# Reordering of the weight-tile loads and of the hi/lo weight splits at the start of the input projection

A Trainium2 kernel in raw Bass, reviewed for correctness before it was run.

## The reference

~~~python
import math
import jax, jax.numpy as jnp
from jax import lax
import numpy as np
D_MODEL = 1024
BATCH = 1
SEQ = 2048
DEPTH = 1
DEC_BATCH = 8
DEC_SEQ = 4
PAST_LEN = 2048
PAGE_SIZE = 128
W_GROUP = D_MODEL // 4
D_MIX = 4 * W_GROUP
N_HEADS = 4
HEAD_DIM = W_GROUP // N_HEADS
N_IN_COLS = 9 * W_GROUP
CONV_A = 4
CONV_B = 3
RGLRU_C = 8.0
POOL_WINDOWS = (2, 4, 8, 16)
POOL_BUF = max(POOL_WINDOWS) - 1
POOL_GROUP = W_GROUP // len(POOL_WINDOWS)
D_FF = 4 * D_MODEL
Q_BLOCK = 128
SB_BIAS_INIT = -7.0
ALPHA = (2.0 * DEPTH) ** 0.25
BETA = (8.0 * DEPTH) ** -0.25
LN_EPS = 1e-5
kernel_name = "hybrid_parallel_heads_decode_step"
def layer_norm(x, g, b):
    xf = x.astype(jnp.float32)
    mu = jnp.mean(xf, -1, keepdims=True)
    var = jnp.mean(jnp.square(xf - mu), -1, keepdims=True)
    return ((xf - mu) * lax.rsqrt(var + LN_EPS) * g + b).astype(x.dtype)
def causal_conv(u, buf, w):
    width = w.shape[0]
    T = u.shape[1]
    ext = jnp.concatenate([buf.astype(u.dtype), u], axis=1)
    y = sum(w[j] * ext[:, j:j + T] for j in range(width))
    return y, ext[:, -(width - 1):]
def rglru(xc, h0, wa, ba, wx, bx, lam):
    B, T, _ = xc.shape
    xh = xc.reshape(B, T, N_HEADS, HEAD_DIM)
    r = jax.nn.sigmoid(jnp.einsum('bthi,hij->bthj', xh, wa).reshape(B, T, W_GROUP) + ba)
    i = jax.nn.sigmoid(jnp.einsum('bthi,hij->bthj', xh, wx).reshape(B, T, W_GROUP) + bx)
    log_a = -RGLRU_C * r.astype(jnp.float32) * jax.nn.softplus(-lam.astype(jnp.float32))
    a = jnp.exp(log_a)
    b = jnp.sqrt(-jnp.expm1(2.0 * log_a)) * (i * xc).astype(jnp.float32)
    def combine(c1, c2):
        a1, b1 = c1
        a2, b2 = c2
        return a1 * a2, a2 * b1 + b2
    a_cum, b_cum = lax.associative_scan(combine, (a, b), axis=1)
    h = a_cum * h0.astype(jnp.float32)[:, None, :] + b_cum
    return h.astype(xc.dtype), h[:, -1].astype(xc.dtype)
def pool_mixer(p, buf, p0, w_pool, scale):
    B, T, _ = p.shape
    ext = jnp.concatenate([buf.astype(p.dtype), p], axis=1)
    extf = ext.astype(jnp.float32)
    cs = jnp.concatenate([jnp.zeros_like(extf[:, :1]), jnp.cumsum(extf, axis=1)], axis=1)
    upper = cs[:, POOL_BUF + 1:]
    pos = p0 + jnp.arange(T)
    outs = []
    for g, w in enumerate(POOL_WINDOWS):
        sl = slice(g * POOL_GROUP, (g + 1) * POOL_GROUP)
        lower = cs[:, POOL_BUF + 1 - w:POOL_BUF + 1 - w + T, sl]
        cnt = jnp.minimum(w, pos + 1).astype(jnp.float32)[None, :, None]
        outs.append((upper[..., sl] - lower) / cnt)
    pooled = jnp.concatenate(outs, axis=-1)
    d = (pooled - p.astype(jnp.float32)).astype(p.dtype).reshape(B, T, len(POOL_WINDOWS), POOL_GROUP)
    y = jnp.einsum('btgi,gij->btgj', d, w_pool).reshape(B, T, W_GROUP) * scale
    return y, ext[:, -POOL_BUF:]
def sb_block(q, k, v, q_start, sb_bias):
    Tq, Tk = q.shape[1], k.shape[1]
    z = jnp.einsum('bqhd,bkhd->bhqk', q.astype(jnp.float32), k.astype(jnp.float32)) * (HEAD_DIM ** -0.5)
    z = z + sb_bias.astype(jnp.float32)[None, :, None, None]
    qpos = q_start + jnp.arange(Tq)
    kpos = jnp.arange(Tk)
    mask = kpos[None, :] < qpos[:, None]
    l = jnp.where(mask, jax.nn.log_sigmoid(-z), 0.0)
    later = jnp.flip(jnp.cumsum(jnp.flip(l, -1), -1), -1) - l
    w = jnp.where(mask, jnp.exp(jax.nn.log_sigmoid(z) + later), 0.0)
    return jnp.einsum('bhqk,bkhd->bqhd', w, v.astype(jnp.float32)).astype(q.dtype)
def stick_breaking(q, k_all, v_all, p0, sb_bias):
    T = q.shape[1]
    outs = []
    for qs in range(0, T, Q_BLOCK):
        qe = min(T, qs + Q_BLOCK)
        outs.append(sb_block(q[:, qs:qe], k_all[:, :p0 + qe], v_all[:, :p0 + qe], p0 + qs, sb_bias))
    return jnp.concatenate(outs, axis=1)
def mixer_layer(x, past_k, past_v, h0, buf_a, buf_b, buf_p, p0,
                w_in, conv_a_w, conv_a_b, lru_wa, lru_ba, lru_wx, lru_bx, lru_lambda,
                conv_b_w, sb_bias, pool_w, pool_scale, w_out):
    B, T, _ = x.shape
    proj = x @ w_in
    xa, ga, xb, gb, gc, q, k, v, xp = jnp.split(proj, 9, axis=-1)
    xc, new_buf_a = causal_conv(xa, buf_a, conv_a_w)
    xc = xc + conv_a_b
    ha, new_h = rglru(xc, h0, lru_wa, lru_ba, lru_wx, lru_bx, lru_lambda)
    ya = ha * jax.nn.gelu(ga)
    uc, new_buf_b = causal_conv(gc * xb, buf_b, conv_b_w)
    yb = gb * uc
    qh = q.reshape(B, T, N_HEADS, HEAD_DIM)
    kh = k.reshape(B, T, N_HEADS, HEAD_DIM)
    vh = v.reshape(B, T, N_HEADS, HEAD_DIM)
    if past_k is None:
        k_all, v_all = kh, vh
    else:
        k_all = jnp.concatenate([past_k.astype(kh.dtype), kh], axis=1)
        v_all = jnp.concatenate([past_v.astype(vh.dtype), vh], axis=1)
    yc = stick_breaking(qh, k_all, v_all, p0, sb_bias).reshape(B, T, W_GROUP)
    yd, new_buf_p = pool_mixer(xp, buf_p, p0, pool_w, pool_scale)
    out = jnp.concatenate([ya, yb, yc, yd], axis=-1) @ w_out
    return out, (kh, vh, new_h, new_buf_a, new_buf_b, new_buf_p)
def sq_relu_mlp(x, w1, w2):
    return jnp.square(jax.nn.relu(x @ w1)) @ w2
def trunk(x, p0, cache_k, cache_v, page_table, states, weights):
    (ln_in_g, ln_in_b, w_in, conv_a_w, conv_a_b, lru_wa, lru_ba, lru_wx, lru_bx, lru_lambda,
     conv_b_w, sb_bias, pool_w, pool_scale, w_out, ln1_g, ln1_b, w_ff1, w_ff2, ln2_g, ln2_b) = weights
    h_s, a_s, b_s, p_s = states
    x = layer_norm(x, ln_in_g, ln_in_b)
    new = []
    for l in range(DEPTH):
        if page_table is None:
            pk = pv = None
        else:
            nb, npg = page_table.shape
            pk = cache_k[l][page_table].reshape(nb, npg * PAGE_SIZE, N_HEADS, HEAD_DIM)
            pv = cache_v[l][page_table].reshape(nb, npg * PAGE_SIZE, N_HEADS, HEAD_DIM)
        mix, st = mixer_layer(x, pk, pv, h_s[l], a_s[l], b_s[l], p_s[l], p0,
                              w_in[l], conv_a_w[l], conv_a_b[l], lru_wa[l], lru_ba[l], lru_wx[l],
                              lru_bx[l], lru_lambda[l], conv_b_w[l], sb_bias[l], pool_w[l], pool_scale[l],
                              w_out[l])
        x = layer_norm(ALPHA * x + mix, ln1_g[l], ln1_b[l])
        x = layer_norm(ALPHA * x + sq_relu_mlp(x, w_ff1[l], w_ff2[l]), ln2_g[l], ln2_b[l])
        new.append(st)
    stacked = [jnp.stack([s[j] for s in new]) for j in range(6)]
    return x, stacked
def setup_inputs(seed: int = 0) -> dict:
    key = jax.random.key(seed)
    ks = iter(jax.random.split(key, 48))
    def nrm(shape, s):
        return jax.random.normal(next(ks), shape, jnp.float32) * s
    n_pages = PAST_LEN // PAGE_SIZE
    n_pool = (DEC_BATCH * n_pages * 5) // 4
    page_table = jax.random.permutation(next(ks), n_pool)[:DEC_BATCH * n_pages]
    page_table = page_table.reshape(DEC_BATCH, n_pages).astype(jnp.int32)
    u = jax.random.uniform(next(ks), (DEPTH, W_GROUP), jnp.float32, 0.9, 0.999)
    lru_lambda = jnp.log(u) - jnp.log1p(-u)
    return {
        "x_prompt": nrm((BATCH, SEQ, D_MODEL), 1.0),
        "x_sample": nrm((DEC_BATCH, DEC_SEQ, D_MODEL), 1.0),
        "cache_k": nrm((DEPTH, n_pool, PAGE_SIZE, N_HEADS, HEAD_DIM), 1.0),
        "cache_v": nrm((DEPTH, n_pool, PAGE_SIZE, N_HEADS, HEAD_DIM), 1.0),
        "state_rglru_h": nrm((DEPTH, DEC_BATCH, W_GROUP), 0.5),
        "state_conv_a": nrm((DEPTH, DEC_BATCH, CONV_A - 1, W_GROUP), 1.0),
        "state_conv_b": nrm((DEPTH, DEC_BATCH, CONV_B - 1, W_GROUP), 1.0),
        "state_pool": nrm((DEPTH, DEC_BATCH, POOL_BUF, W_GROUP), 1.0),
        "page_table": page_table,
        "ln_in_g": 1.0 + nrm((D_MODEL,), 0.02),
        "ln_in_b": nrm((D_MODEL,), 0.02),
        "w_in": nrm((DEPTH, D_MODEL, N_IN_COLS), D_MODEL ** -0.5),
        "conv_a_w": nrm((DEPTH, CONV_A, W_GROUP), CONV_A ** -0.5),
        "conv_a_b": nrm((DEPTH, W_GROUP), 0.01),
        "lru_wa": nrm((DEPTH, N_HEADS, HEAD_DIM, HEAD_DIM), HEAD_DIM ** -0.5),
        "lru_ba": nrm((DEPTH, W_GROUP), 0.01),
        "lru_wx": nrm((DEPTH, N_HEADS, HEAD_DIM, HEAD_DIM), HEAD_DIM ** -0.5),
        "lru_bx": nrm((DEPTH, W_GROUP), 0.01),
        "lru_lambda": lru_lambda,
        "conv_b_w": nrm((DEPTH, CONV_B, W_GROUP), CONV_B ** -0.5),
        "sb_bias": SB_BIAS_INIT + nrm((DEPTH, N_HEADS), 0.1),
        "pool_w": nrm((DEPTH, len(POOL_WINDOWS), POOL_GROUP, POOL_GROUP), POOL_GROUP ** -0.5),
        "pool_scale": 1.0 + nrm((DEPTH, W_GROUP), 0.02),
        "w_out": nrm((DEPTH, D_MIX, D_MODEL), BETA * D_MIX ** -0.5),
        "ln1_g": 1.0 + nrm((DEPTH, D_MODEL), 0.02),
        "ln1_b": nrm((DEPTH, D_MODEL), 0.02),
        "w_ff1": nrm((DEPTH, D_MODEL, D_FF), BETA * D_MODEL ** -0.5),
        "w_ff2": nrm((DEPTH, D_FF, D_MODEL), BETA * D_FF ** -0.5),
        "ln2_g": 1.0 + nrm((DEPTH, D_MODEL), 0.02),
        "ln2_b": nrm((DEPTH, D_MODEL), 0.02),
    }
def reference(x_prompt, x_sample, cache_k, cache_v, state_rglru_h, state_conv_a, state_conv_b, state_pool,
              page_table, ln_in_g, ln_in_b, w_in, conv_a_w, conv_a_b, lru_wa, lru_ba, lru_wx, lru_bx,
              lru_lambda, conv_b_w, sb_bias, pool_w, pool_scale, w_out, ln1_g, ln1_b, w_ff1, w_ff2, ln2_g, ln2_b):
    weights = (ln_in_g, ln_in_b, w_in, conv_a_w, conv_a_b, lru_wa, lru_ba, lru_wx, lru_bx, lru_lambda,
               conv_b_w, sb_bias, pool_w, pool_scale, w_out, ln1_g, ln1_b, w_ff1, w_ff2, ln2_g, ln2_b)
    B = x_prompt.shape[0]
    dt = x_prompt.dtype
    prompt_states = (jnp.zeros((DEPTH, B, W_GROUP), dt),
                     jnp.zeros((DEPTH, B, CONV_A - 1, W_GROUP), dt),
                     jnp.zeros((DEPTH, B, CONV_B - 1, W_GROUP), dt),
                     jnp.zeros((DEPTH, B, POOL_BUF, W_GROUP), dt))
    y_prompt, sp = trunk(x_prompt, 0, None, None, None, prompt_states, weights)
    sample_states = (state_rglru_h, state_conv_a, state_conv_b, state_pool)
    past_len = page_table.shape[1] * PAGE_SIZE
    y_sample, ss = trunk(x_sample, past_len, cache_k, cache_v, page_table, sample_states, weights)
    return (y_prompt, y_sample, sp[0], sp[1], ss[0], ss[1], sp[2], ss[2], sp[3], ss[3], sp[4], ss[4], sp[5], ss[5])
_drawn_inputs = setup_inputs
def setup_inputs(seed=0):
    import zlib
    import numpy as np
    out = dict(_drawn_inputs(seed))
    spreads = {}
    factors = {'cache_k': 6.439,
     'cache_v': 5.132,
     'lru_ba': 22.691,
     'lru_bx': 8.0,
     'sb_bias': 8.0,
     'pool_scale': 27.862,
     'ln1_g': 7.765,
     'ln1_b': 7.541,
     'ln2_g': 7.448,
     'ln2_b': 7.98}
    for name, (base, spread) in spreads.items():
        noise = np.random.default_rng([zlib.crc32(name.encode()), seed]).standard_normal(out[name].shape)
        drawn = base * np.exp(spread * noise) if base else spread * noise
        out[name] = __import__('jax').numpy.asarray(drawn.astype(out[name].dtype))
    for name, factor in factors.items():
        out[name] = (out[name] * factor).astype(out[name].dtype)
    return out
~~~

## The kernel before

This version deadlocked:

~~~text
DeadlockException: Deadlock detected!
simulate(): machine quiescent with 40 timeline(s) still parked — deadlock:
  core 0 I-19613: parked on SemWait { wait: SyncWait { sync_type: semaphore, id: 107, ant_name: Some("x1_stored"), wait_mode: sem_ge_imm, wait_value: Some(16), wait_reg: None }, receive_overhead_ns: 4 }
  core 0 I-24888: parked on SemWait { wait: SyncWait { sync_type: semaphore, id: 107, ant_name: Some("x1_stored"), wait_mode: sem_ge_imm, wait_value: Some(16), wait_reg: None }, receive_overhead_ns: 11 }
  core 0 I-29042: parked on SemWait { wait: SyncWait { sync_type: semaphore, id: 117, ant_name: Some("stage_stored0"), wait_mode: sem_ge_imm, wait_value: Some(368), wait_reg: None }, receive_overhead_ns: 8 }
  core 0 I-4039: parked on DeviceAcquire { device: Engine { engine: PE, component: WAIT_STAGE }, role: OTHER, parts: DeviceParts { mask: 65535, mode: 0 } }
  core 0 I-4039: parked on SemWait { wait: SyncWait { sync_type: semaphore, id: 114, ant_name: Some("x_lo_made"), wait_mode: sem_ge_imm, wait_value: Some(5), wait_reg: None }, receive_overhead_ns: 29 }
  core 0 I-4040: parked on DeviceAcquire { device: Engine { engine: PE, component: WAIT_STAGE }, role: OTHER, parts: DeviceParts { mask: 65535, mode: 0 } }
  core 0 I-4041: parked on DeviceAcquire { device: Engine { engine: PE, component: WAIT_STAGE }, role: OTHER, parts: DeviceParts { mask: 65535, mode: 0 } }
[cut]
~~~

Parts that the change does not touch are left out, as marked.

~~~python
from contextlib import ExitStack, contextmanager
import numpy as np
import concourse.bass as bass
from concourse import mybir
F32 = mybir.dt.float32
F32R = mybir.dt.float32r
I32 = mybir.dt.int32
ACT = mybir.ActivationFunctionType
ALU = mybir.AluOpType
P = 128
D = 1024
KT = D // P
SEQ = 2048
DECB, DECT = 8, 4
SMP = DECB * DECT
TOK = SEQ + SMP
BLK = 416
NB = TOK // BLK
ROW = 104
NR = BLK // ROW
NC_IN = 18
FT = 32
HF = FT // 2
NN = 8
D1 = 4
PRO = KT + NN
SA_, SB_ = 0, HF - NN
SC_ = SB_ + HF
SD_ = SC_ + HF
SE_ = SD_ + D1
SD2 = SE_ + KT
SN_ = SD2 + HF - D1
STEPS = SN_ + NN
LAST = STEPS - KT - NN
TOTAL = PRO + (NB - 1) * STEPS + LAST
HD = 64
NH = 4
PAGE = 128
NPG = 16
PAST = NPG * PAGE
RING = 4
QT = SEQ // P
AHEAD = 2
ZB = 3
CHW = 512
ALPHA = 2.0 ** 0.25
EPS = 1e-5
RC = 8.0
BUFA, BUFB, BUFP = 3, 2, 15
WINDOWS = (2, 4, 8, 16)
FAR = -1e30
XA, GA, XB, GB, GC, Q, K, V, XP = range(9)
ORDER = [(g, c) for g in (XA, GA, XB, GC, GB, XP, K, V, Q) for c in (0, 1)]
AT = {gc: n for n, gc in enumerate(ORDER)}
K0 = AT[K, 0]
PCW, PCB, PBA, PBX, PLAM, PBW, PSC, PINV, NPV = 0, 4, 5, 6, 7, 8, 11, 12, 13
SO_H, SO_A, SO_B, SO_P = 0, 1 + DECB, 1 + DECB + BUFA * (1 + DECB), 1 + DECB + (BUFA + BUFB) * (1 + DECB)
SO_N = (1 + DECB) * (1 + BUFA + BUFB + BUFP)
NATB = NR * NB
XFB = NB * KT // 2
CONST_ALL = 16 * 18
# ... lines 62 to 95 left out
STEPS_B = FT + FT + KT
N_STEPS = KT + NB * STEPS_B - KT
CH = SEQ // CHW
SETS = [(c, h, a) for c in range(CH) for h in range(NH) for a in range(c, -1, -1)]
N_SETS, N_UNITS = len(SETS), 4 * len(SETS)
FIRST = [SETS.index((c, h, c)) for c in range(CH) for h in range(NH)]
FINAL = [SETS.index((c, h, 0)) for c in range(CH) for h in range(NH)]
ALONE = 20
SLOTS = N_UNITS + 4
SHARE = (50, 50, SLOTS - ALONE - 100)
SLOT_AT = {}
# ... lines 107 to 109 left out
KORD = (0, 1, 2, 3, 6, 7, 4, 5)
NEED = (4, 8, 12, 16, 16)
GRP = 4
P_STEPS = [(p, b) for b in range(NB) for p in range(GRP)] + [(p, b) for p in range(GRP, NC_IN) for b in range(NB)]
N_P = len(P_STEPS)
STG = 4
STORES = [16 * len(range(u, N_P, STG)) for u in range(STG)]
# ... lines 117 to 124 left out
def build(nc, x_all, w_all, pvec, lnp, rows2, gates_a, gates_x, poolw, sbh, sbr, masks, ident_d, ck, cv, ptab,
          st_h, st_a, st_b, st_p, y_out, kv_out, so_out):
    ctx = ExitStack()
    with ctx:
        def sb(name, shape, dt=F32, stack=ctx):
            return stack.enter_context(nc.sbuf_tensor(name, shape, dt))
        def sem(name):
            return ctx.enter_context(nc.semaphore(name))
        proj_d = nc.dram_tensor("proj_scratch", (NC_IN, P, TOK), F32, kind="Internal").ap()
        x1_d = nc.dram_tensor("x1_scratch", (KT, P, TOK), F32, kind="Internal").ap()
        y_d = nc.dram_tensor("mixed_scratch", (KT, P, TOK), F32, kind="Internal").ap()
        vn_d = nc.dram_tensor("vnew_scratch", (SMP, 2 * P), F32, kind="Internal").ap()
        wts_d = nc.dram_tensor("sample_weights_scratch", (P, NPG * P), F32, kind="Internal").ap()
        wtn_d = nc.dram_tensor("new_weights_scratch", (DECT, P), F32, kind="Internal").ap()
        PS = ctx.enter_context(nc.psum_tensor("PS", [P, 8, 512], F32))
# ... lines 140 to 185 left out
        with ExitStack() as e2:
            wtS = sb("wtS", [P, NPG, P], F32, e2)
            wtN = sb("wtN", [DECT, P], F32, e2)
            MW = SEQ + BUFP + DECB * (BUFP + DECT)
# ... lines 190 to 260 left out
        s_ws, s_wtr, s_wte = sem("w_sample_made"), sem("w_sample_transposed"), sem("wT_sample_made")
        s_vin = [sem(f"v_pages_in{n}") for n in range(RING)]
        s_vuse, s_vnuse = sem("v_pages_used"), sem("v_new_used")
        s_vnin = [sem("v_new_in0"), sem("v_new_in1")]
        s_vnt, s_vnat, s_vnst = sem("v_new_transposed"), sem("v_new_natural"), sem("v_new_stored")
        s_yse, s_yst = sem("yc_sample_made"), sem("yc_stored")
        s_tri, s_sel = sem("triangle_made"), sem("triangle_rounded")
        s_wts = sem("sample_weights_saved")
        s_qin, s_qhi, s_qlo = sem("q_in"), sem("q_hi_made"), sem("q_lo_made")
        s_kin2, s_khi, s_klo = sem("k_in"), sem("k_hi_made"), sem("k_lo_made")
        s_vin2, s_vtr, s_vhi, s_vlo = sem("v_in"), sem("v_transposed"), sem("v_hi_made"), sem("v_lo_made")
        s_z, s_sn, s_car, s_scan2, s_w = sem("z_done"), sem("sn_made"), sem("carry_set"), sem("scan_made"), sem("w_made")
        s_tr, s_wth, s_wtl, s_av = sem("w_transposed"), sem("wT_hi_made"), sem("wT_lo_made"), sem("av_done")
        s_ylow, s_yc, s_yc_st = sem("y_low_made"), sem("y_head_made"), sem("y_head_stored")
        s_yin, s_yin2, s_x1in = sem("y_in"), sem("y_attention_in"), sem("x1_in")
        s_afree = sem("a_pair_used")
        s_yh, s_yl = sem("y_hi_made"), sem("y_lo_made")
        s_step, s_oev, s_ft = sem("step_done"), sem("outproj_evacuated"), sem("forward_transposed")
        s_r, s_hf, s_hh, s_hl = sem("relu_made"), sem("h_full_made"), sem("h_hi_made"), sem("h_lo_made")
        s_fev = sem("mlp_evacuated")
        s_xfa, s_xfd = sem("x_full_even_made"), sem("x_full_odd_made")
        s_row, s_out, s_so = sem("row_scaled"), sem("y_stored"), sem("state_stored")
        s_gb = sem("gb_in")
        s_wts_in = sem("sample_weights_in")
        def wait_apart(eng, sem, value):
            eng.wait_ge(sem, value)
            eng.nop(nofuse=True)
        class Tally:
            def __init__(self, eng, sem):
                self.eng, self.sem, self.base, self.n = eng, sem, 0, 0
            def up(self, ins):
                ins.then_inc(self.sem, 1)
                self.n += 1
            def sync(self):
                wait_apart(self.eng, self.sem, self.base + self.n)
            def op(self, ins):
                self.up(ins)
                self.sync()
            @contextmanager
            def loop(self, count, per):
                base, n = self.base, self.n
                with self.eng.Fori(0, count) as i:
                    self.base, self.n = base + n + i * per, 0
                    yield i
                    assert self.n == per, (self.n, per)
                self.base, self.n = base, n + count * per
        block = ctx.enter_context(nc.Block())
        @block.sync
        def _(sp):
            n_const = [0]
            def const(dst, src):
                sp.dma_start(dst, src).then_inc(s_const, 16)
                n_const[0] += 16
            def load_raw(p):
                if p >= 2:
                    sp.wait_ge(s_wl, p - 1)
                sp.dma_start(raw[:, p % 2, :], w_all[p]).then_inc(s_raw[p % 2], 16)
            def load_rows(b):
                if b >= 2:
                    sp.wait_ge(s_bt, (b - 1) * KT)
                for j in range(NR):
                    at = b * BLK + j * ROW
                    sp.dma_start(x_rows(b)[0:ROW, j, :], x_all[at:at + ROW]).then_inc(s_xin[b % 2], 16)
            def store_x1(b, k):
                sp.wait_ge(s_xfa, b * 4 + k // 2 + 1)
                sp.wait_ge(s_xfd, b * 4 + k // 2 + 1)
                sp.dma_start(x1_d[k:k + 2, :, b * BLK:(b + 1) * BLK].rearrange("k p t -> p k t"), xf[:, k % 4:k % 4 + 2, :]).then_inc(s_t1st, 16)
            def store_stage(j):
                p, b = P_STEPS[j]
                dst = kv_out[p - K0] if K0 <= p < K0 + 4 else proj_d[p]
                sp.wait_ge(s_ev1, j + 1)
                sp.dma_start(dst[:, b * BLK:(b + 1) * BLK], stage[:, j % STG, :]).then_inc(s_stg[j % STG], 16)
            const(ident[:, :], ident_d)
            const(ln_gb[:, :, :], lnp)
            load_rows(0)
            load_raw(0)
            load_raw(1)
            load_rows(1)
            load_raw(2)
            load_raw(3)
            const(pv[:, :, :], pvec)
            const(mask[:, :], masks)
            const(bias_h[:, 0:NH], sbh)
            const(bias_h[:, NH:NH + 1], sbr)
            load_raw(4)
            load_raw(5)
            for b in range(NB):
                store_x1(b, 0)
                if b:
                    store_stage(b * GRP - 4)
                    store_stage(b * GRP - 3)
                store_x1(b, 2)
                if b:
                    store_stage(b * GRP - 2)
                store_x1(b, 4)
                store_x1(b, 6)
                if b + 2 < NB:
                    load_rows(b + 2)
                if b:
                    store_stage(b * GRP - 1)
            sp.wait_ge(s_mzero, 1)
            for c in range(2):
                for n, src in enumerate((gates_a, gates_x, poolw)):
                    for h in range(2):
                        const(gsel[HD * h:HD * h + HD, c, n, HD * h:HD * h + HD], src[2 * c + h])
            assert n_const[0] == CONST_ALL
            for j in range((NB - 1) * GRP, N_P):
                p, b = P_STEPS[j]
                store_stage(j)
                if p >= GRP and b == 1 and p + 2 < NC_IN + 2:
                    load_raw(p + 2)
            for u in range(STG):
                sp.wait_ge(s_stg[u], STORES[u])
            sp.wait_ge(s_t1st, 16 * NB * 4)
            sp.dma_start(ptb[:, :], ptab).then_inc(s_pt, 16)
            for c in range(2):
                for n, (src, t) in enumerate(((proj_d, AT[Q, 0]), (kv_out, 0), (kv_out, 2))):
                    sp.dma_start(kqs[:, 2 * n + c, :], src[t + c, :, SEQ:TOK]).then_inc(s_kqs, 16)
            sp.wait_ge(s_pt, 16)
            with sp.Fori(0, NPG // 4) as c:
                for b in range(DECB):
                    ids = [sp.value_load(ptb[0:1, bass.ds(c * 4 + (b * NPG + g), 1)], min_val=0, max_val=ck.shape[0] - 1)
                           for g in range(4)]
                    sp.wait_ge(s_ktr, c * DECB + (b + 1))
                    for g in range(4):
                        sp.dma_start(kpg[:, b % RING, g, :], ck[bass.ds(ids[g], 1)].rearrange("o p n -> p (o n)")).then_inc(
                            s_kin[b % RING], 16)
            sp.wait_ge(s_vnat, 2)
            sp.dma_start(vn_d, vnat[:, :]).then_inc(s_vnst, 16)
            sp.wait_ge(s_vnst, 16)
            sp.wait_ge(s_wte, 5)
            sp.dma_start(wts_d, wtS[:, :, :].rearrange("p a b -> p (a b)")).then_inc(s_wts, 16)
            sp.dma_start(wtn_d, wtN[:, :]).then_inc(s_wts, 16)
            def load_weights(n):
                sp.wait_ge(s_wl, n + (NC_IN - 1))
                sp.dma_start(raw[:, n % 2, :], w_all[tile_at(n)]).then_inc(s_raw[n % 2], 16)
            load_weights(2)
            load_weights(3)
            for m in s_mst:
                sp.wait_ge(m, 32)
            sp.wait_ge(s_so, 16)
            sp.wait_ge(s_wts, 32)
            def load_q(w):
                c, h = divmod(w, NH)
                rows = proj_d[AT[Q, h // 2], HD * (h % 2):HD * (h % 2) + HD, c * CHW:(c + 1) * CHW]
                if w:
                    sp.wait_ge(s_qlo, w)
                for half in range(2):
                    sp.dma_start(qst[HD * half:HD * half + HD, :], rows).then_inc(s_qin, 16)
            def load_k(v):
                c, h, a = SETS[v]
                rows = kv_out[h // 2, HD * (h % 2):HD * (h % 2) + HD, a * CHW:(a + 1) * CHW]
                if v:
                    sp.wait_ge(s_klo, v)
                for half in range(2):
                    sp.dma_start(kst[HD * half:HD * half + HD, :], rows).then_inc(s_kin2, 16)
            def load_v(v):
                c, h, a = SETS[v]
                if v:
                    sp.wait_ge(s_vtr, v)
                sp.dma_start(vst[:, :], kv_out[2 + h // 2, HD * (h % 2):HD * (h % 2) + HD, a * CHW:(a + 1) * CHW]).then_inc(s_vin2, 16)
            def attention(tau):
                if tau % 4 == 0 and tau // 4 < N_SETS:
                    load_v(tau // 4)
                if tau % 4 == 3 and (tau + 5) // 4 < N_SETS:
                    load_k((tau + 5) // 4)
                if tau % 4 == 2 and (tau + 6) // 4 in FIRST:
                    load_q(FIRST.index((tau + 6) // 4))
                if tau % 4 == 3 and (tau - 7) // 4 in FINAL:
                    w = FINAL.index((tau - 7) // 4)
                    c, h = divmod(w, NH)
                    sp.wait_ge(s_yc, w + 1)
                    sp.dma_start(y_d[4 + h // 2, HD * (h % 2):HD * (h % 2) + HD, c * CHW:(c + 1) * CHW], ych[:, :]).then_inc(s_yc_st, 16)
            def cols(b):
                return slice(b * BLK, (b + 1) * BLK)
            def load_x1(b):
                if b:
                    sp.wait_ge(s_fev, (b - 1) * FT + KT)
                sp.dma_start(xr[:, :, :], x1_d[:, :, cols(b)].rearrange("k p t -> p k t")).then_inc(s_x1in, 16)
            def load_y(b):
                if b:
                    sp.wait_ge(s_bt, NB * KT + b * KT)
                if b > 1:
# ... lines 444 to 733 left out
                    if k == 0:
                        pe.wait_ge(s_nat, NATB + b * NR + NR)
                    if k >= 4:
                        pe.wait_ge(s_xfd if k % 2 else s_xfa, XFB + b * 4 + (k - 4) // 2 + 1)
                    for j in range(NR):
                        ins = pe.transpose(PS[:, 4 + k % 4, j * ROW:(j + 1) * ROW], nat3[0:ROW, j, k * P:(k + 1) * P],
                                           ident[0:ROW, 0:ROW])
                    ins.then_inc(s_bt, 1)
            def norm2_row(b, j):
                if j == 0:
                    pe.wait_ge(s_fev, (b + 1) * FT)
                if j >= 2:
                    pe.wait_ge(s_row, b * NR + j - 1)
                forward(acc, 0, j, 0)
            for tau in range(ALONE):
                attention(tau)
            for n in range(N_STEPS):
                b, r = divmod(n - KT, STEPS_B)
                if n == KT:
                    attention_paused(ALONE)
                    for j in range(NR):
                        norm1_row(0, j)
                    norm1_back(0, range(KT))
                if b >= 0:
                    if b < NB - 1 and r in (65, 67):
                        if r == 65 and b < len(SHARE):
                            attention_paused(ALONE + sum(SHARE[:b + 1]))
                        norm1_row(b + 1, r - 65)
                        norm1_row(b + 1, r - 64)
                    if b < NB - 1 and r in (69, 70, 71):
                        norm1_back(b + 1, (2 * r - 138, 2 * r - 137))
                    if b >= 1 and r == 0:
                        norm1_back(b, (6, 7))
                    if b >= 1 and r in (1, 3, 5, 7):
                        norm2_row(b - 1, r // 2)
                    if b >= 1 and r == 8:
                        pe.wait_ge(s_row, b * NR)
                    if b == 3 and 8 <= r < 40:
                        sample_values(r - 8)
                if n in SLOT_AT:
                    attention(SLOT_AT[n])
                dense(n)
            for j in range(NR):
                norm2_row(NB - 1, j)
        @block.scalar
        def _(act):
            own = Tally(act, s_act)
            def split_hi(p):
                act.wait_ge(s_raw[p % 2], 16 * (p // 2 + 1))
                if p >= 4:
                    act.wait_ge(s_pst, last_p_step(p - 4) + 1)
                act.activation(wp_hi(p), raw[:, p % 2, :], ACT.Copy).then_inc(s_wh, 1)
            def norm(src, dst, j, col):
                act.activation(dst, src, ACT.Identity, bias=nmr[0:ROW, col:col + 1], scale=rstd[0:ROW, col:col + 1]).then_inc(s_nat, 1)
            def block_std(b):
                act.wait_ge(s_ve, b + 1)
                act.activation(std[0:ROW, :], var[0:ROW, :], ACT.Sqrt).then_inc(s_std, 1)
            def block_norm(b):
                act.wait_ge(s_nmr, b + 1)
                for j in range(NR):
                    norm(x_rows(b)[0:ROW, j, :], x_rows(b)[0:ROW, j, :], j, j)
            def block_back(b, ks):
                for k in ks:
                    if k % 2 == 0:
                        q = b * 4 + k // 2
                        act.wait_ge(s_bt, b * KT + k + 1)
                        if q >= 2:
                            act.wait_ge(s_t1st, 16 * (q - 1))
                            act.wait_ge(s_xl, b * KT + k - 3)
                        act.activation(xf[:, k % 4, :], PS[:, 4 + k % 4, 0:BLK], ACT.Identity, bias=ln_gb[:, 1, k:k + 1],
                                       scale=ln_gb[:, 0, k:k + 1]).then_inc(s_xfa, 1)
                        wait_apart(act, s_xfa, b * 4 + k // 2 + 1)
                    else:
                        act.wait_ge(s_xfd, b * 4 + k // 2 + 1)
                    act.activation(x_hi(b)[:, k, :], xf[:, k % 4, :], ACT.Copy).then_inc(s_xh, 1)
            def put_out(j):
                act.wait_ge(s_pst, j + 1)
                if j >= STG:
                    act.wait_ge(s_stg[j % STG], 16 * (j // STG))
                act.activation(stage[:, j % STG, :], PS[:, j % 3, 0:BLK], ACT.Copy).then_inc(s_ev1, 1)
            act.wait_ge(s_const, 32)
            block_std(0)
            block_norm(0)
            split_hi(0)
            block_std(1)
            for b in range(NB):
                j = (b - 1) * GRP
                if b:
                    put_out(j)
                    put_out(j + 1)
                block_back(b, range(4))
                if b:
                    put_out(j + 2)
                block_back(b, range(4, KT))
                if b == 0:
                    split_hi(1)
                    split_hi(2)
                    split_hi(3)
                if b + 1 < NB:
                    block_norm(b + 1)
                if b + 2 < NB:
                    block_std(b + 2)
                if b:
                    put_out(j + 3)
            for j in range((NB - 1) * GRP, N_P):
                p, b = P_STEPS[j]
                put_out(j)
                if b == NB - 1 and p + 4 < NC_IN + 2:
                    split_hi(p + 4)
            def gates(n0, c, dst, func, bias, scale=1.0):
                n = n0
                for a in range(0, TOK, CHW):
                    w = min(CHW, TOK - a)
                    act.wait_ge(s_gps, n + 1)
                    act.activation(dst[:, a:a + w], PS[:, 6 + n % 2, 0:w], func, bias=bias, scale=scale).then_inc(s_gev, 1)
                    n += 1
                return n
            act.wait_ge(s_vnt, 2)
            for c in range(2):
                act.activation(vnat[:, c * P:(c + 1) * P], PS[0:SMP, 6 + c, 0:P], ACT.Copy).then_inc(s_vnat, 1)
            act.sem_inc(s_kte, 2)
            n = 0
            act.wait_ge(s_const, CONST_ALL)
            act.wait_ge(s_lam, 1)
            own.up(act.activation(lam[:, :, 1], lam[:, :, 0], ACT.Exp, scale=-1.0))
            act.wait_ge(s_lam, 2)
            own.up(act.activation(lam[:, :, 3], lam[:, :, 2], ACT.Ln))
            def lru_gates(c):
                nonlocal n
                act.wait_ge(s_lam, 3)
                act.wait_ge(s_mst[1], 16 * c)
                n = gates(n, c, mx[3], ACT.Sigmoid, pv[:, c, PBA:PBA + 1])
                n = gates(n, c, mx[4], ACT.Sigmoid, pv[:, c, PBX:PBX + 1])
                act.wait_ge(s_gev, n)
                own.up(act.activation(mx[3][:, 0:TOK], mx[3][:, 0:TOK], ACT.Tanh, scale=lam[:, c, 7:8]))
                own.sync()
                own.up(act.activation(mx[5][:, 0:TOK], mx[3][:, 0:TOK], ACT.Sqrt))
                act.wait_ge(s_mld[0], (c + 1) * 96)
                own.up(act.activation(mx[1][:, 0:TOK], mx[1][:, 0:TOK], ACT.Gelu_apprx_tanh))
            def pooled(c):
                nonlocal n
                act.wait_ge(s_mst[0], 16 * (c + 1))
                n = gates(n, c, mx[6], ACT.Copy, 0.0, pv[:, c, PSC:PSC + 1])
                act.wait_ge(s_gev, n)
                act.sem_inc(s_mxa, 1)
            def new_scores():
                act.wait_ge(s_zn, 1)
                act.activation(sS[:, PAST:PAST + DECT], PS[:, 5, 0:DECT], ACT.Sigmoid, bias=bias_h[:, NH:NH + 1], scale=HD ** -0.5)
                act.activation(nS[:, PAST:PAST + DECT], PS[:, 5, 0:DECT], ACT.Sigmoid, bias=nbias_h[:, NH:NH + 1],
                               scale=-HD ** -0.5).then_inc(s_sns, 1)
            def keys(c):
                for b in range(DECB):
                    act.wait_ge(s_ktr, c * DECB + (b + RING + 1))
                    act.wait_ge(s_kmm, c * DECB + (b + 1))
                    act.activation(kts[:, b % 2, :, :], PS[:, 2 * (b % 2):2 * (b % 2) + 2, :], ACT.Copy).then_inc(s_kte, 1)
                wait_apart(act, s_kmm, c * DECB + (DECB + 2))
                own_c = bass.ds(c * CHW, CHW)
                act.activation(sS[:, own_c], PS[:, 4, :], ACT.Sigmoid, bias=bias_h[:, NH:NH + 1], scale=HD ** -0.5)
                act.activation(nS[:, own_c], PS[:, 4, :], ACT.Sigmoid, bias=nbias_h[:, NH:NH + 1], scale=-HD ** -0.5).then_inc(s_sns, 1)
            lru_gates(0)
            with act.Fori(0, 2) as c:
                keys(c)
            pooled(0)
            keys(2)
            lru_gates(1)
            keys(3)
            new_scores()
            for g in range(4):
                act.wait_ge(s_wtr, g + 1)
                act.activation(wtS[:, 4 * g:4 * g + 4, :].rearrange("p a b -> p (a b)"), PS[:, g, :], ACT.Copy).then_inc(s_wte, 1)
            act.wait_ge(s_wtr, 5)
            act.activation(wtN[:, :], PS[0:DECT, 5, 0:P], ACT.Copy).then_inc(s_wte, 1)
            pooled(1)
            def round_q(w):
                act.wait_ge(s_qin, 32 * (w + 1))
                if w >= 2:
                    act.wait_ge(s_z, 4 * FIRST[w - 1])
                act.activation(qs[:, w % 2, :], qst[:, :], ACT.Copy).then_inc(s_qhi, 1)
            def round_k(v):
                act.wait_ge(s_kin2, 32 * (v + 1))
# ... lines 914 to 1014 left out
            round_q(0)
            round_k(0)
            for tau in range(ALONE):
                attention(tau)
            for g in range(4):
                split_y(0, g)
            for n in range(N_STEPS + 1):
                if n and step_at(n - 1)[0] == "up":
                    hidden(n - 1)
                hi_ahead(n + 2)
                if n in SLOT_AT:
                    attention(SLOT_AT[n])
                b, r = divmod(n - KT, STEPS_B)
                if n == KT:
                    norm1_rows(0, (0, 1))
                    norm1_rows(0, (2, 3))
                    norm1_back(0, range(KT))
                if b >= 0 and n < N_STEPS:
                    if b < NB - 1 and r == 55:
                        for g in range(3):
                            split_y(b + 1, g)
                    if b < NB - 1 and r == 56:
                        split_y(b + 1, 3)
                    if b < NB - 1 and r in (65, 67):
                        norm1_rows(b + 1, (r - 65, r - 64))
                    if b < NB - 1 and r in (69, 70, 71):
                        norm1_back(b + 1, (2 * r - 138, 2 * r - 137))
                    if b >= 1 and r == 0:
                        norm1_back(b, (6, 7))
                    if b >= 1 and r in (1, 3, 5, 7):
                        norm2_std(b - 1, r // 2)
            for j in range(NR):
                norm2_std(NB - 1, j)
        @block.vector
        def _(dve):
            own = Tally(dve, s_dve)
            def split_lo(p):
                dve.wait_ge(s_wh, p + 1)
                dve.tensor_tensor(wp_lo(p), raw[:, p % 2, :], wp_hi(p).bitcast(F32), ALU.subtract).then_inc(s_wl, 1)
            def block_var(b):
                dve.wait_ge(s_xin[b % 2], 16 * NR * (b // 2 + 1))
                for j in range(NR):
                    for h in range(2):
                        ins = dve.bn_stats(bn[0:ROW, j, h, :], x_rows(b)[0:ROW, j, h * 512:(h + 1) * 512])
                own.up(ins)
                own.sync()
                if b:
                    dve.wait_ge(s_nmr, b)
                for j in range(NR):
                    ins = dve.bn_aggr(mv[0:ROW, j, :], bn[0:ROW, j, :, :])
                own.up(ins)
                own.sync()
                if b:
                    dve.wait_ge(s_std, b)
                dve.tensor_scalar(var[0:ROW, :], mv[0:ROW, :, 1], EPS, None, ALU.add).then_inc(s_ve, 1)
            def block_nmr(b):
                dve.wait_ge(s_std, b + 1)
                if b:
                    dve.wait_ge(s_nat, NR * b)
                own.up(dve.reciprocal(rstd[0:ROW, :], std[0:ROW, :]))
                own.sync()
                dve.scalar_tensor_tensor(out=nmr[0:ROW, :], in0=mv[0:ROW, :, 0], scalar=-1.0, in1=rstd[0:ROW, :], op0=ALU.mult,
                                         op1=ALU.mult).then_inc(s_nmr, 1)
            def block_back(b, ks):
                for k in ks:
                    if k % 2:
                        q = b * 4 + k // 2
                        dve.wait_ge(s_bt, b * KT + k + 1)
                        if q >= 2:
                            dve.wait_ge(s_t1st, 16 * (q - 1))
                            dve.wait_ge(s_xh, b * KT + k - 3)
                        dve.tensor_scalar(xf[:, k % 4, :], PS[:, 4 + k % 4, 0:BLK], ln_gb[:, 0, k:k + 1], ln_gb[:, 1, k:k + 1],
                                          ALU.mult, ALU.add).then_inc(s_xfd, 1)
                        for d in (k - 1, k):
                            dve.wait_ge(s_xh, b * KT + d + 1)
                            dve.tensor_tensor(x_lo(b)[:, d, :], xf[:, d % 4, :], x_hi(b)[:, d, :].bitcast(F32), ALU.subtract).then_inc(s_xl, 1)
            dve.memset(gsel[:, :, :, :], 0.0).then_inc(s_mzero, 1)
            dve.wait_ge(s_tri, 1)
            dve.tensor_copy(above[:, :], tri[:, :])
            dve.wait_ge(s_const, 32)
            dve.tensor_copy(ident_r[:, :], ident[:, :]).then_inc(s_sel, 1)
            block_var(0)
            block_nmr(0)
            split_lo(0)
            block_var(1)
            for b in range(NB):
                block_back(b, range(4))
                if b + 1 < NB:
                    block_nmr(b + 1)
                block_back(b, range(4, KT))
                if b == 0:
                    split_lo(1)
                    split_lo(2)
                    split_lo(3)
                if b + 2 < NB:
                    block_var(b + 2)
            for p in range(GRP, NC_IN + 2):
                split_lo(p)
            dve.wait_ge(s_pst, N_P)
            for u in range(STG):
                dve.wait_ge(s_stg[u], STORES[u])
            dve.wait_ge(s_t1st, 16 * NB * 4)
            def op(ins):
                own.up(ins)
                own.sync()
            def conv(dst, src, c, col, taps, halo, bias):
                ext = ext_of(src, halo)
                dst_s = dst[:, SEQ:TOK].rearrange("p (b t) -> p b t", b=DECB)
                for j in range(taps):
                    for d_, s_ in ((dst[:, 0:SEQ], src[:, j:j + SEQ]), (dst_s, ext[:, :, j:j + DECT])):
                        if j == 0:
                            own.up(dve.tensor_scalar(d_, s_, pv[:, c, col:col + 1], bias, ALU.mult, ALU.add))
                        else:
                            own.up(dve.scalar_tensor_tensor(out=d_, in0=s_, scalar=pv[:, c, col + j:col + j + 1], in1=d_,
                                                            op0=ALU.mult, op1=ALU.add))
                    own.sync()
            dve.wait_ge(s_const, CONST_ALL)
            op(dve.tensor_scalar(nbias_h[:, :], bias_h[:, :], -1.0, None, ALU.mult))
            L = lambda n: lam[:, :, n]
            lamv = pv[:, :, PLAM]
            op(dve.tensor_scalar(L(4), lamv, -1.0, None, ALU.mult))
            dve.tensor_tensor(L(0), lamv, L(4), ALU.max).then_inc(s_lam, 1)
            dve.wait_ge(s_act, 1)
            dve.tensor_scalar(L(2), L(1), 1.0, None, ALU.add).then_inc(s_lam, 1)
            dve.wait_ge(s_lam, 2)
            op(dve.tensor_scalar(L(5), L(2), -1.0, None, ALU.add))
            op(dve.tensor_scalar(L(6), L(5), 0.0, None, ALU.is_equal))
            op(dve.tensor_tensor(L(5), L(5), L(6), ALU.add))
            op(dve.reciprocal(L(5), L(5)))
            dve.wait_ge(s_act, 2)
            op(dve.tensor_tensor(L(5), L(5), L(3), ALU.mult))
            op(dve.tensor_tensor(L(5), L(5), L(6), ALU.add))
            op(dve.tensor_tensor(L(5), L(5), L(1), ALU.mult))
            op(dve.scalar_tensor_tensor(out=L(5), in0=L(4), scalar=0.0, in1=L(5), op0=ALU.max, op1=ALU.add))
            dve.tensor_scalar(L(7), L(5), RC / 2, None, ALU.mult).then_inc(s_lam, 1)
            op(dve.memset(qbd[:, :], 0.0))
            dve.wait_ge(s_kqs, 96)
            for h in range(NH):
                rows = slice(HD * (h % 2), HD * (h % 2) + HD)
                a = (h // 2) * P + h * DECT
                dst = qbd[rows, a:a + DECB * 272].rearrange("p (b s) -> p b s", s=272)[:, :, 0:DECT]
                dve.tensor_copy(dst, kqs[rows, h // 2, :].rearrange("p (b t) -> p b t", b=DECB)).then_inc(s_qbd, 1)
            def sample_weights():
                dve.wait_ge(s_sns, 6)
                new = slice(PAST, PAST + DECT)
                own.up(dve.tensor_tensor(sS[:, new], sS[:, new], mask[:, 0:DECT], ALU.mult))
                op(dve.scalar_tensor_tensor(out=nS[:, new], in0=nS[:, new], scalar=-1.0, in1=mask[:, 0:DECT], op0=ALU.add, op1=ALU.mult))
                op(dve.tensor_scalar(nS[:, new], nS[:, new], 1.0, None, ALU.add))
                W = PAST + DECT
                own.up(dve.memset(pS[:, W:W + 1], 1.0))
                op(dve.tensor_tensor_scan(rev(pS[:, 0:W]), rev(nS[:, :]), rev(nS[:, :]), 1.0, ALU.mult, ALU.bypass))
                dve.tensor_tensor(sS[:, :], sS[:, :], pS[:, 1:W + 1], ALU.mult).then_inc(s_ws, 1)
            for c in range(2):
                dve.wait_ge(s_mld[0], (c + 1) * 96)
                op(dve.memset(mx[0][:, 0:BUFA], 0.0))
                conv(mx[2], mx[0], c, PCW, 4, BUFA, pv[:, c, PCB:PCB + 1])
                dve.sem_inc(s_xc, 1)
                nb = 1 + DECB
                own.up(dve.tensor_copy(so[:, c, SO_A:SO_A + BUFA], mx[0][:, SEQ:SEQ + BUFA]))
                op(dve.tensor_copy(so[:, c, SO_A + BUFA:SO_A + BUFA * nb].rearrange("p (b t) -> p b t", b=DECB),
                                   ext_of(mx[0], BUFA)[:, :, DECT:]))
                dve.wait_ge(s_act, 4 + 3 * c)
                T = lambda n: mx[n][:, 0:TOK]
                op(dve.tensor_scalar(T(7), T(3), 1.0, None, ALU.add))
                op(dve.reciprocal(T(7), T(7)))
                own.up(dve.tensor_scalar(T(3), T(7), 2.0, -1.0, ALU.mult, ALU.add))
                own.up(dve.scalar_tensor_tensor(out=T(5), in0=T(5), scalar=2.0, in1=T(7), op0=ALU.mult, op1=ALU.mult))
                op(dve.tensor_tensor(T(4), T(4), T(2), ALU.mult))
                op(dve.tensor_tensor(T(5), T(5), T(4), ALU.mult))
                dve.wait_ge(s_mst[2], 16 * c)
                own.up(dve.tensor_tensor_scan(mx[6][:, 0:SEQ], mx[3][:, 0:SEQ], mx[5][:, 0:SEQ], 0.0, ALU.mult, ALU.add))
                for b in range(DECB):
                    ts = slice(SEQ + b * DECT, SEQ + (b + 1) * DECT)
                    own.up(dve.tensor_tensor_scan(mx[6][:, ts], mx[3][:, ts], mx[5][:, ts], hs[:, c, b:b + 1], ALU.mult, ALU.add))
                own.sync()
                own.up(dve.tensor_copy(so[:, c, SO_H:SO_H + 1], mx[6][:, SEQ - 1:SEQ]))
# ... lines 1191 to 1460 left out
def kernel(**inputs):
# ... lines 1462 to 1482 left out
    arrays = {
# ... lines 1484 to 1487 left out
        "sbr": np.tile(np.repeat(f["sb_bias"][0], DECT), DECB)[:, None],
# ... lines 1489 to 1497 left out
    args = [nc.dram_tensor(k, a.shape, mybir.dt.from_np(a.dtype), kind="ExternalInput").ap() for k, a in arrays.items()]
    args += [nc.dram_tensor(k, s, F32, kind="ExternalOutput").ap() for k, s in outs.items()]
# ... lines 1500 to 1518 left out
~~~

## The change

The change removes a wait cycle from the start of the input projection. Weight tile 1 is now split into its high and low parts straight after tile 0 on the Scalar and Vector engines, so the sync queue can pass the loads of tiles 2 and 3 before any block-0 store of the normalised input. The loads of tiles 4 and 5 move behind the block-0 stores and the row load of block 2, because their raw slots are freed only by the splits of tiles 2 and 3. Arithmetic, buffers and semaphore totals stay as they were.

~~~diff
--- before.py
+++ after.py
@@ -341,10 +341,8 @@
             const(pv[:, :, :], pvec)
             const(mask[:, :], masks)
             const(bias_h[:, 0:NH], sbh)
             const(bias_h[:, NH:NH + 1], sbr)
-            load_raw(4)
-            load_raw(5)
             for b in range(NB):
                 store_x1(b, 0)
                 if b:
                     store_stage(b * GRP - 4)
@@ -355,8 +353,11 @@
                 store_x1(b, 4)
                 store_x1(b, 6)
                 if b + 2 < NB:
                     load_rows(b + 2)
+                if b == 0:
+                    load_raw(4)
+                    load_raw(5)
                 if b:
                     store_stage(b * GRP - 1)
             sp.wait_ge(s_mzero, 1)
             for c in range(2):
@@ -814,8 +815,9 @@
             act.wait_ge(s_const, 32)
             block_std(0)
             block_norm(0)
             split_hi(0)
+            split_hi(1)
             block_std(1)
             for b in range(NB):
                 j = (b - 1) * GRP
                 if b:
@@ -825,9 +827,8 @@
                 if b:
                     put_out(j + 2)
                 block_back(b, range(4, KT))
                 if b == 0:
-                    split_hi(1)
                     split_hi(2)
                     split_hi(3)
                 if b + 1 < NB:
                     block_norm(b + 1)
@@ -1095,16 +1096,16 @@
             dve.tensor_copy(ident_r[:, :], ident[:, :]).then_inc(s_sel, 1)
             block_var(0)
             block_nmr(0)
             split_lo(0)
+            split_lo(1)
             block_var(1)
             for b in range(NB):
                 block_back(b, range(4))
                 if b + 1 < NB:
                     block_nmr(b + 1)
                 block_back(b, range(4, KT))
                 if b == 0:
-                    split_lo(1)
                     split_lo(2)
                     split_lo(3)
                 if b + 2 < NB:
                     block_var(b + 2)
~~~

## The check

The check is the build for the chip, then a run in the instruction-level simulator with its race detector on. The run must end, and the outputs must be finite and agree with the reference within bounds. The ways it can end:

A. it passes
B. a data race: two accesses to the same memory (SBUF, PSUM or DRAM) that nothing orders, a PSUM bank conflict among them
C. a semaphore race: a wait that different increments can meet, or an increment or clear that is not ordered with a wait and can change what the wait sees
D. deadlock or hang: instructions wait on each other for ever, whether the build finds the cycle, the simulator stops, or the run times out
E. NaN or inf turns up in an output or on the way
F. wrong values: finite, but they differ from the reference by more than the check allows
G. a read of memory that was never written or still holds another tile's data, or an access out of bounds
H. the build refuses the kernel: no space, an operand or instruction that the hardware rules do not allow, or a check of the builder such as low-precision accumulation
I. the chip stops the program with an error

## The review, before the run

**The reported cycle.** Before the change, `load_raw(3)` waited for `s_wl` 2. That is `split_lo(1)`, which the Vector engine placed after `block_back(0, range(4, KT))`. That part waits for `s_t1st` 16, a store queued behind `load_raw(3)`. Now `split_hi(1)` and `split_lo(1)` run before the block loop and need only `load_raw(1)`, which waits for nothing. `load_raw(2)` and `load_raw(3)` pass. This cycle is closed.

**Block 0 after the change.**
- Sync issues stores (0,0) to (0,6), then `load_rows(2)` (`s_bt` 8), then `load_raw(4)` (`s_wl` 3) and `load_raw(5)` (`s_wl` 4).
- `split_hi(2)` and `split_hi(3)` need `s_raw` at 32 on each slot, from loads 2 and 3, which are already issued.
- `block_var(2)` needs `s_xin[0]` at 128, from `load_rows(2)`, which has no later dependency. Safe.

**Raw slots and splits.** Each `load_raw(p)` waits for `s_wl` p-1, so `split_lo(p-2)` has finished with the slot. `s_raw` is kept per slot. The early split of tile 1 writes its own slot of the weight ring. Safe.

**Statistics buffers.** `block_std(1)` overwrites `std` only after `block_norm(0)` waited for `s_nmr` 1, which follows the reciprocal. `block_nmr(1)` waits for `s_nat` 4 before it rewrites `rstd`. Safe.

**Stage ring, blocks 1 to 4.** `put_out(4)` needs `s_stg[0]` 16, from `store_stage(0)`, issued in block 1. All four stores of a group precede their reuse. Safe on the visible code.

**Weight tiles from 6 on.** With NB = 5 and GRP = 4, `P_STEPS[16..19]` are (0,4), (1,4), (2,4), (3,4). Index 20 is (4,0) and 21 is (4,1).

The Scalar engine's tail loop calls `put_out(j)`, then `split_hi(p + 4)` whenever `b == NB - 1` and `p + 4 < NC_IN + 2`:
- j = 16: `split_hi(4)` needs `s_raw[0]` 48, from loads 0, 2 and 4. Met.
- j = 17: `split_hi(5)` needs `s_raw[1]` 48, from loads 1, 3 and 5. Met.
- j = 18: `split_hi(6)` needs `s_raw[0]` 16 * (6 // 2 + 1) = 64. This takes a fourth load into that slot, `load_raw(6)`.

Sync issues `load_raw(p + 2)` only under `if p >= GRP and b == 1`. Load 6 therefore comes at p = 4, b = 1, j = 21, after `store_stage(21)`. That store waits for `s_ev1` 22, and sync first has to pass `store_stage(19)`, which waits for `s_ev1` 20.

`s_ev1` stands at 19 while the Scalar engine sits in `split_hi(6)`, because `put_out(19)` comes after it in program order. Sync waits for Scalar and Scalar waits for a load behind sync. No other visible instruction raises `s_raw[0]` in this phase: `load_weights` comes later on the same sync queue. `split_lo(6)` then waits for ever on `s_wh` 7, and the tensor engine stalls when it needs banks or weights.

The data condition is not the obstacle. `s_wl` 5 is reached after `split_hi(4)` at j = 16, so the load could go out then. Its place in the sync queue is the problem.

**Other doubt.** `s_t1st` is one semaphore for two `xf` pair slots. Store q-1 can be in flight when the wait for store q-2 (`16 * (q - 1)`) is tested. The Trainium skill's page on DMA says that two DMAs in flight on one semaphore can satisfy such a wait early. If the detector does not treat one queue's completions as ordered, this would be reported earlier in the run.

**Numerics and operands.** The change moves existing calls only. Shapes, dtypes and accumulation flags are unchanged.

Least trusted place: the tail loop's `split_hi(p + 4)` against sync's `load_raw(p + 2)`.

Chances: A 4%, B 4%, C 8%, D 80%, E 1%, F 1%, G 1%, H 1%, I 0%.

Forecast: D

## The result

The version failed with a semaphore race.

~~~text
SemaphoreRace: Activation (I-19615) waits for semaphore $107 x1_stored >= 16, which can be met by SP (I-74) (incremented it to 16) and also by SP (I-77) (incremented it to 32): on hardware the wait may pass after either.
~~~

## The repair

A later version passed the same check. Against the failing version:

~~~diff
--- before.py
+++ after.py
@@ -232,19 +232,19 @@
                     vnew = sb("vnew", [DECT, 2, 2 * P], F32, e4)
                     ycs = sb("ycs", [P, 2, SMP], F32, e4)
         def w_hi(n):
             return wh[:, n % 3, :] if n % 3 < 2 else whc[:, :]
         def w_lo(n):
             return wl[:, n % 3, :] if n % 3 < 2 else wlc[:, :]
         s_const = sem("const_in")
         s_raw = [sem("raw_in0"), sem("raw_in1")]
         s_wh, s_wl = sem("w_hi_made"), sem("w_lo_made")
-        s_xin, s_t1st = [sem("xin_in_a"), sem("xin_in_b")], sem("x1_stored")
+        s_xin, s_t1st = [sem("xin_in_a"), sem("xin_in_b")], [sem("x1_stored_a"), sem("x1_stored_b")]
         s_ve, s_std, s_nmr = sem("var_made"), sem("std_made"), sem("nmr_made")
         s_nat = sem("tile_normalised")
         s_bt = sem("back_transposed")
         s_xh, s_xl = sem("x_hi_made"), sem("x_lo_made")
         s_pst, s_ev1 = sem("proj_step_done"), sem("proj_evacuated")
         s_stg = [sem(f"stage_stored{n}") for n in range(STG)]
         s_act, s_dve, s_pool = sem("act_own"), sem("dve_own"), sem("pool_own")
         s_mld = [sem("mix_loaded_a"), sem("mix_loaded_b"), sem("mix_loaded_d")]
         s_mzero = sem("mix_halo_zeroed")
@@ -318,19 +318,19 @@
             def load_rows(b):
                 if b >= 2:
                     sp.wait_ge(s_bt, (b - 1) * KT)
                 for j in range(NR):
                     at = b * BLK + j * ROW
                     sp.dma_start(x_rows(b)[0:ROW, j, :], x_all[at:at + ROW]).then_inc(s_xin[b % 2], 16)
             def store_x1(b, k):
                 sp.wait_ge(s_xfa, b * 4 + k // 2 + 1)
                 sp.wait_ge(s_xfd, b * 4 + k // 2 + 1)
-                sp.dma_start(x1_d[k:k + 2, :, b * BLK:(b + 1) * BLK].rearrange("k p t -> p k t"), xf[:, k % 4:k % 4 + 2, :]).then_inc(s_t1st, 16)
+                sp.dma_start(x1_d[k:k + 2, :, b * BLK:(b + 1) * BLK].rearrange("k p t -> p k t"), xf[:, k % 4:k % 4 + 2, :]).then_inc(s_t1st[k // 2 % 2], 16)
             def store_stage(j):
                 p, b = P_STEPS[j]
                 dst = kv_out[p - K0] if K0 <= p < K0 + 4 else proj_d[p]
                 sp.wait_ge(s_ev1, j + 1)
                 sp.dma_start(dst[:, b * BLK:(b + 1) * BLK], stage[:, j % STG, :]).then_inc(s_stg[j % STG], 16)
             const(ident[:, :], ident_d)
             const(ln_gb[:, :, :], lnp)
             load_rows(0)
             load_raw(0)
@@ -362,23 +362,24 @@
             sp.wait_ge(s_mzero, 1)
             for c in range(2):
                 for n, src in enumerate((gates_a, gates_x, poolw)):
                     for h in range(2):
                         const(gsel[HD * h:HD * h + HD, c, n, HD * h:HD * h + HD], src[2 * c + h])
             assert n_const[0] == CONST_ALL
             for j in range((NB - 1) * GRP, N_P):
                 p, b = P_STEPS[j]
                 store_stage(j)
-                if p >= GRP and b == 1 and p + 2 < NC_IN + 2:
-                    load_raw(p + 2)
+                if b == NB - 1 and p + 6 < NC_IN + 2:
+                    load_raw(p + 6)
             for u in range(STG):
                 sp.wait_ge(s_stg[u], STORES[u])
-            sp.wait_ge(s_t1st, 16 * NB * 4)
+            for m in s_t1st:
+                sp.wait_ge(m, 16 * NB * 2)
             sp.dma_start(ptb[:, :], ptab).then_inc(s_pt, 16)
             for c in range(2):
                 for n, (src, t) in enumerate(((proj_d, AT[Q, 0]), (kv_out, 0), (kv_out, 2))):
                     sp.dma_start(kqs[:, 2 * n + c, :], src[t + c, :, SEQ:TOK]).then_inc(s_kqs, 16)
             sp.wait_ge(s_pt, 16)
             with sp.Fori(0, NPG // 4) as c:
                 for b in range(DECB):
                     ids = [sp.value_load(ptb[0:1, bass.ds(c * 4 + (b * NPG + g), 1)], min_val=0, max_val=ck.shape[0] - 1)
                            for g in range(4)]
@@ -793,19 +794,19 @@
                 act.wait_ge(s_nmr, b + 1)
                 for j in range(NR):
                     norm(x_rows(b)[0:ROW, j, :], x_rows(b)[0:ROW, j, :], j, j)
             def block_back(b, ks):
                 for k in ks:
                     if k % 2 == 0:
                         q = b * 4 + k // 2
                         act.wait_ge(s_bt, b * KT + k + 1)
                         if q >= 2:
-                            act.wait_ge(s_t1st, 16 * (q - 1))
+                            act.wait_ge(s_t1st[q % 2], 16 * (q // 2))
                             act.wait_ge(s_xl, b * KT + k - 3)
                         act.activation(xf[:, k % 4, :], PS[:, 4 + k % 4, 0:BLK], ACT.Identity, bias=ln_gb[:, 1, k:k + 1],
                                        scale=ln_gb[:, 0, k:k + 1]).then_inc(s_xfa, 1)
                         wait_apart(act, s_xfa, b * 4 + k // 2 + 1)
                     else:
                         act.wait_ge(s_xfd, b * 4 + k // 2 + 1)
                     act.activation(x_hi(b)[:, k, :], xf[:, k % 4, :], ACT.Copy).then_inc(s_xh, 1)
             def put_out(j):
                 act.wait_ge(s_pst, j + 1)
@@ -1076,19 +1077,19 @@
                 own.sync()
                 dve.scalar_tensor_tensor(out=nmr[0:ROW, :], in0=mv[0:ROW, :, 0], scalar=-1.0, in1=rstd[0:ROW, :], op0=ALU.mult,
                                          op1=ALU.mult).then_inc(s_nmr, 1)
             def block_back(b, ks):
                 for k in ks:
                     if k % 2:
                         q = b * 4 + k // 2
                         dve.wait_ge(s_bt, b * KT + k + 1)
                         if q >= 2:
-                            dve.wait_ge(s_t1st, 16 * (q - 1))
+                            dve.wait_ge(s_t1st[q % 2], 16 * (q // 2))
                             dve.wait_ge(s_xh, b * KT + k - 3)
                         dve.tensor_scalar(xf[:, k % 4, :], PS[:, 4 + k % 4, 0:BLK], ln_gb[:, 0, k:k + 1], ln_gb[:, 1, k:k + 1],
                                           ALU.mult, ALU.add).then_inc(s_xfd, 1)
                         for d in (k - 1, k):
                             dve.wait_ge(s_xh, b * KT + d + 1)
                             dve.tensor_tensor(x_lo(b)[:, d, :], xf[:, d % 4, :], x_hi(b)[:, d, :].bitcast(F32), ALU.subtract).then_inc(s_xl, 1)
             dve.memset(gsel[:, :, :, :], 0.0).then_inc(s_mzero, 1)
             dve.wait_ge(s_tri, 1)
             dve.tensor_copy(above[:, :], tri[:, :])
@@ -1108,19 +1109,20 @@
                     split_lo(2)
                     split_lo(3)
                 if b + 2 < NB:
                     block_var(b + 2)
             for p in range(GRP, NC_IN + 2):
                 split_lo(p)
             dve.wait_ge(s_pst, N_P)
             for u in range(STG):
                 dve.wait_ge(s_stg[u], STORES[u])
-            dve.wait_ge(s_t1st, 16 * NB * 4)
+            for m in s_t1st:
+                dve.wait_ge(m, 16 * NB * 2)
             def op(ins):
                 own.up(ins)
                 own.sync()
             def conv(dst, src, c, col, taps, halo, bias):
                 ext = ext_of(src, halo)
                 dst_s = dst[:, SEQ:TOK].rearrange("p (b t) -> p b t", b=DECB)
                 for j in range(taps):
                     for d_, s_ in ((dst[:, 0:SEQ], src[:, j:j + SEQ]), (dst_s, ext[:, :, j:j + DECT])):
                         if j == 0:
~~~

## Why

**Where the message comes from.** `s_t1st` is `sem("x1_stored")`. Each `store_x1(b, k)` call on the sync queue issues two waits and one `dma_start` that ends in `.then_inc(s_t1st, 16)`. The first call, `store_x1(0, 0)`, brings the semaphore to 16 and the second, `store_x1(0, 2)`, to 32. These are the two increments the tool names. I-74 and I-77 lie three instructions apart, which fits one call.

The Scalar engine's wait is `act.wait_ge(s_t1st, 16 * (q - 1))` in `block_back`. The value 16 needs q = 2, so b = 0 and k = 4. The wait protects `xf[:, k % 4, :]`: tile 4 goes into slot 0, which the first store reads.

**Why both increments can meet it.** `store_x1(0, 2)` waits only for `s_xfa` 2 and `s_xfd` 2. The Scalar engine itself waits for `s_xfd` 2 at k = 3 and has produced `s_xfa` 2 at k = 2. When it reaches k = 4, nothing holds the second store back, and no line makes that store wait for the first. Two stores can then be in flight on one semaphore, and a count of 16 does not say that the first has finished. The wait means "store 0 is done" but tests "16 increments from anyone". Vector's wait on the odd tiles has the same form.

**Why it shows only now.** In the earlier version Vector had `block_back(0, range(4, KT))` before `split_lo(1)`, and sync had `load_raw(3)` before `store_x1(0, 0)`. Vector waited for the store and sync waited for the split, so no x1 store was issued. The earlier report has I-19613 parked on `x1_stored` at 16. The moved `split_hi(1)` adds two Scalar instructions ahead of it, which matches I-19615. The change let the stores run; it did not create the shared semaphore.

**What removes it.** The repair makes `s_t1st` a pair, increments `s_t1st[k // 2 % 2]`, and waits on `s_t1st[q % 2]` for `16 * (q // 2)`. As a block has four pairs, `q % 2` equals `k // 2 % 2`. For q = 2 the wait is `s_t1st[0]` at 16, which only store 0 has raised. The next increment of that semaphore comes from store 2. That store needs `s_xfa` 3 and `s_xfd` 3, which Scalar and Vector produce only after passing their own waits. So at most one store per semaphore is in flight at these waits. This is a cure, not silence: each wait now names the store that frees its slot. The closing waits change to `16 * NB * 2` = 160 on each, ten stores apiece, to keep the totals.

**What has nothing to do with it.** `load_raw(p + 6)` under `b == NB - 1` does not touch `x1_stored`. By the code it answers a later deadlock. Scalar's order is `put_out(18)`, `split_hi(6)`, `put_out(19)`. Sync's order is `store_stage(18)`, `store_stage(19)`, `store_stage(20)`, `store_stage(21)`, `load_raw(6)`. `split_hi(6)` needs `load_raw(6)`, while `store_stage(19)` needs `put_out(19)`. No report shows a run reaching that point, so this deadlock is read from the code and was not seen.

**Not settled.** No run shows the semaphore change alone or the load change alone.

## On a chip

It could do harm: the Trainium skill's page "DMA: Bandwidth & Descriptors" says that two DMAs in flight on one semaphore can fill a count between them before the earlier one has landed, and reports stale reads from this on trn2. Here an early pass could let tile 4 overwrite `xf` slot 0 while the first store still reads it, so wrong data could reach `x1_d`. That page's case is a load and this one is a store whose source is reused, so the carry-over is inferred from the code, and nothing shown says how often it would happen.

## The review in hindsight

The review named the cause but chose another letter. It wrote that `s_t1st` "is one semaphore for two `xf` pair slots" and that "Store q-1 can be in flight when the wait for store q-2" is tested, which is the reported race.

The step left unfinished is "If the detector does not treat one queue's completions as ordered, this would be reported earlier in the run." The condition was left open and C got 8%. The DMA page speaks of the chip and not of the detector, but it points one way: completion is not FIFO per issuing engine, and one semaphore per in-flight slot is the rule. The neighbouring semaphores `s_raw`, `s_xin` and `s_stg` already follow that rule; `s_t1st` did not.

Position decided the rest. The doubtful wait is at b = 0, k = 4, while the deadlock at `split_hi(6)` comes in the tail loop after all five blocks. With both faults standing, the first failure is the earlier one. The deadlock argument itself holds on the visible code, and the repair moves that load and the ones after it, but no run shows it. The review had the order right ("earlier in the run") but gave the earlier fault too little weight.

## What to carry to other kernels

When a change breaks a deadlock, recheck every wait behind the old stopping point, since code that never ran has not been checked for races. For a DMA semaphore, ask whether a second DMA on it can be issued before the wait for the first has passed; if so, and no line makes the second wait for the first, directly or through another engine, and the wait is for less than the total of all of them, make the second wait for the first or give each in-flight slot its own semaphore, even when one queue issues both. When two faults are found, place both in execution order before deciding which is met first.
